# A change to a kernel

A Trainium2 kernel in Tile. Each change is traced through the code before it is run; then its result is given, and at the end why.

## The inputs

From the reference program:

~~~python
D_MODEL = 1024
BATCH = 1
SEQ = 256
DEPTH = 1
MIX_WIDTH = D_MODEL
S5_WIDTH = D_MODEL // 4
S5_GROUP_DIM = 16
S5_GROUPS = S5_WIDTH // S5_GROUP_DIM
S5_STATE = 64
SSD_INNER = MIX_WIDTH - S5_WIDTH
SSD_HEAD_DIM = 64
SSD_HEADS = SSD_INNER // SSD_HEAD_DIM
SSD_GROUPS = 4
SSD_HPG = SSD_HEADS // SSD_GROUPS
SSD_STATE = 128
SSD_CONV = 4
SSD_CHUNK = 128
SSD_CONV_DIM = SSD_INNER + 2 * SSD_GROUPS * SSD_STATE
IN_COLS = S5_WIDTH + SSD_INNER + SSD_CONV_DIM + SSD_HEADS
MEM_LEN = 256
XA_HEADS = 4
XA_HEAD_DIM = D_MODEL // XA_HEADS
D_FF = 256 * ((8 * D_MODEL // 3 + 255) // 256)
FFN_CONV = 3
NORM_EPS = 1e-6
DEPTH_2 = 2
N_MIXERS = 3
ROPE_THETA = 500000.0
BLOCK = 128
NEG_INF = -1e30
SWA_HEADS = 16
SWA_KV_HEADS = 4
SWA_HEAD_DIM = D_MODEL // SWA_HEADS
SWA_GROUP = SWA_HEADS // SWA_KV_HEADS
SWA_WINDOW = 128
SWA_ROT = SWA_HEAD_DIM // 4
RWKV_HEAD_DIM = 64
RWKV_HEADS = D_MODEL // RWKV_HEAD_DIM
RWKV_DECAY_LORA = 64
RWKV_A_LORA = 64
RWKV_GATE_LORA = 160
def setup_inputs(seed=0):
    out = dict(first_inputs(seed))
    for name, value in second_inputs(seed + 1).items():
        if name != "x":
            out[name + "_2"] = value
    return out
def setup_inputs(seed=0):
    import zlib
    import numpy as np
    out = dict(_drawn_inputs(seed))
    spreads = {}
    factors = {'s5_lambda_re': 200.0,
     's5_lambda_im': 3.067,
     's5_log_dt': 3.193,
     's5_b_re': 4.183,
     's5_b_im': 4.206,
     's5_c_re': 4.318,
     's5_c_im': 4.279,
     'ssd_conv_b': 3.603,
     'ssd_d': 4.634,
     'ssd_norm_w': 2.705,
     'xa_norm_w': 8.0,
     'mem_norm_w': 8.0,
     'ffn_norm_w': 3.228,
     'ffn_conv_b': 8.0,
     'swa_q_gain_2': 7.111,
     'swa_k_gain_2': 7.47,
     'swa_sinks_2': 8.0,
     'rwkv_w1_2': 4.171,
     'rwkv_w2_2': 4.148,
     'rwkv_lnx_b_2': 24.393,
     'ffn_conv_b_2': 3.328,
     'rwkv_lnx_w_2': 3.202}
    for name, (base, spread) in spreads.items():
        noise = np.random.default_rng([zlib.crc32(name.encode()), seed]).standard_normal(out[name].shape)
        drawn = base * np.exp(spread * noise) if base else spread * noise
        out[name] = __import__('jax').numpy.asarray(drawn.astype(out[name].dtype))
    for name, factor in factors.items():
        out[name] = (out[name] * factor).astype(out[name].dtype)
    return out
~~~

## The kernel

This version passes the check below. Parts that the changes do not touch are left out, as marked.

~~~python
import math
from itertools import chain
from contextlib import ExitStack
import numpy as np
import concourse.bass as bass
import concourse.tile as tile
from concourse import mybir
F32 = mybir.dt.float32
FR = mybir.dt.float32r
I32 = mybir.dt.int32
AF = mybir.ActivationFunctionType
ALU = mybir.AluOpType
AX = mybir.AxisListType
PSUM = bass.MemoryType.PSUM
T = 256
D = 1024
KD = 8
# ... lines 18 to 23 left out
        self.at = {}
# ... lines 25 to 33 left out
        self.at[name] = pieces
# ... lines 35 to 59 left out
WL = layout()
# ... lines 61 to 63 left out
        self.at = {}
    def add(self, name, *shape):
        size = int(np.prod(shape))
        self.at[name] = (self.n, shape)
# ... lines 68 to 194 left out
    def put(arr, name, a, rows=128):
        o, shape = LAYOUTS[arr].at[name]
        par[arr][:rows, o:o + int(np.prod(shape))] = np.asarray(a).reshape(rows, -1)
    def p(name, a, rows=128):
        put(next(n for n in ("par0", "par", "parm", "pars", "para") if name in LAYOUTS[n].at), name, a, rows)
    def p2(name, a, rows=128):
# ... lines 201 to 276 left out
        self.k, self.n, self.pool, self.tiles = k, n, pool or k.sp, []
# ... lines 278 to 288 left out
class K:
    def __init__(self, ctx, tc, I, O, dbg=None):
        self.tc, self.nc, self.I, self.O = tc, tc.nc, I, O
# ... lines 292 to 300 left out
        self.ident = self.p("ident")
        self.ones = self.p("ones")
    def open_psum(self, acc, ps):
        self.psum = ExitStack()
        enter = lambda n, b: self.psum.enter_context(self.tc.tile_pool(name=n, bufs=b, space=PSUM, reuse_waits="tile"))
        self.pa, self.pm = enter("pa", acc), enter("pm", ps)
# ... lines 307 to 312 left out
        self.rings, self.more, self.piece, self.raws = [(self.wp, 2)], None, 0, 2
# ... lines 314 to 322 left out
        self.rings, self.more, self.piece = [(self.wp, 2)], None, 0
    def more_weights(self, pieces):
        self.less_weights()
        self.more = self.tc.tile_pool(name="wm", bufs=1, side="right", reuse_waits="tile")
# ... lines 327 to 330 left out
        self.rings, self.more, self.piece = self.rings[:1], None, 0
# ... lines 332 to 341 left out
    def acc(self, shape=(128, 512), name="acc"):
        return self.pa.tile(list(shape), F32, tag="acc", name=name)
    def ps(self, shape=(128, 512), name="ps"):
        return self.pm.tile(list(shape), F32, tag="ps", name=name)
    def raw_tile(self):
        return self.wp.tile([128, 8, CW], F32, tag="raw", name="raw", bufs=self.raws)
    def raw(self, i, kt, k0=0):
        t = self.raw_tile()
        self.nc.sync.dma_start(t[:, :kt], self.I["wall"][i, :, k0 * CW:(k0 + kt) * CW].rearrange("p (k c) -> p k c", c=CW))
        return t
    def load(self, i, kt, low=None, k0=0, whole=False):
        nc = self.nc
        wp, pieces = self.rings[0 if self.piece < 2 else 1]
        self.piece = (self.piece + 1) % sum(n for _, n in self.rings)
        low = low or (nc.vector, nc.vector)
        raw = self.raw(i, kt, k0)
        out = []
        for k in range(0, kt, 4):
# ... lines 360 to 362 left out
            nc.scalar.copy(wh[:, :n], raw[:, k:k + n])
# ... lines 364 to 368 left out
    def weights(self, name, c, low=None, after=()):
        with ExitStack() as es:
            for i in after:
                es.enter_context(self.tc.issue_after(i.ins))
            return [w for i, _, kt in WL.at[name][c] for w in self.load(i, kt, low)]
    def mm3(self, ps, a, b, start, stop, shared=False):
        mm = self.nc.tensor.matmul
        mm(ps, a[0], b[0], start=start, stop=False, skip_group_check=shared)
        mm(ps, a[1], b[0], start=False, stop=False, skip_group_check=shared)
        mm(ps, a[0], b[1], start=False, stop=stop, skip_group_check=shared)
    def gemm_fm(self, name, xk, evac, pair=False, chunks=None, psum=None, ws=None):
        psum = psum or self.acc
        given = ws
        for c in chunks or range(len(WL.at[name])):
            ws = given or self.weights(name, c)
            both = psum() if pair else None
            for m in range(2):
                ps = both[:, m * T:(m + 1) * T] if pair else psum((128, T))
                for k, (wh, wl) in enumerate(ws):
                    cols = slice(m * 128, m * 128 + 128)
# ... lines 389 to 391 left out
            if pair:
                evac(c, both.rearrange("p (m t) -> p m t", t=T))
    def whole_fm(self, ws, x, evac):
        ps = self.acc((128, 2, T))
# ... lines 396 to 400 left out
    def whole_tm(self, ws, x, evac):
        ps = self.acc((128, 2, CW))
# ... lines 403 to 407 left out
    def piece_of(self, name, c):
        i, _, kt = WL.at[name][c][0]
        return self.raw(i, kt)
    def gemm_late(self, name, xk, evac, early, low=(None,) * 4, after=(), pair=False):
        ws, ps = {}, {}
        def part(c, ks, m):
            cols = slice(m * 128, m * 128 + 128)
            for k in ks:
                self.mm3(ps[c][:, m], tuple(w[:, cols] for w in ws[c][k]), xk(k), m == k == 0, k == KD - 1, True)
        for c in range(len(WL.at[name])):
            if c % 3 == 0:
                some = range(c, min(c + 3, len(WL.at[name])))
                for i in some:
                    ws[i] = self.weights(name, i, low[i], after if i == 3 else ())
                    ps[i] = self.acc((128, 2, T))
                for k in range(early):
                    for i in some:
                        for m in range(2):
                            part(i, (k,), m)
            for m in range(2):
                part(c, range(early, KD), m)
# ... lines 429 to 433 left out
    def gemm_tm(self, name, xk, evac, chunks=None, low=None, ahead=True):
        chunks = list(chunks or range(len(WL.at[name])))
# ... lines 436 to 438 left out
        for c, after in zip(chunks, chunks[1:] + [None]):
# ... lines 440 to 444 left out
            if len(w) <= KD:
                ps = self.acc((128, 2, CW))
            for h in range(2):
                p = ps[:, h] if len(w) <= KD else self.acc((128, CW))
# ... lines 449 to 456 left out
    def rsqrt(self, v, name, pool=None, y=None):
        nc = self.nc
        sp = pool or self.sp
        shape = list(v.shape)
# ... lines 461 to 465 left out
        for _ in range(3):
# ... lines 467 to 470 left out
    def split(self, x, h, l, g=None):
        nc = self.nc
        if g is None:
            nc.scalar.copy(h, x)
# ... lines 475 to 484 left out
        ps = self.ps((128, 2), "tsum") if out is None else out
# ... lines 486 to 490 left out
    def rstd(self, sums, n=D, eps=EPS, name="rs"):
# ... lines 492 to 494 left out
    def across(self, rs, name="rb", pool=None, copy=None):
        nc = self.nc
        dg = self.sp.tile([128, 2, 128], F32, tag="dg", name="dg", bufs=1)
        for h in range(2):
            nc.vector.tensor_scalar(dg[:, h], self.ident, rs[:, h:h + 1], None, op0=ALU.mult)
        ps = self.ps((128, T), "bc")
        nc.tensor.matmul(ps, self.ones, dg.rearrange("p a b -> p (a b)"), start=True, stop=True)
        rb = (pool or self.sp).tile([128, T], F32, tag=name, name=name, bufs=1)
        (copy or nc.scalar.copy)(rb, ps)
# ... lines 504 to 507 left out
        def put(m, ps=None):
# ... lines 509 to 527 left out
        V = self.nc.vector
        ps = self.ps((128, 4), "tsum")
# ... lines 530 to 536 left out
PLAN = {
# ... lines 538 to 549 left out
    'pfirst': 3,
    'mlow': 117,
    'xm': (0, 0, 0, 0, 0),
    'xe': 6,
    'qe': 4,
    'pq': 7,
    'tl': 1,
    'st': (1, 1, 1, 3, 1, 1, 1, 1),
    'rbp': 1,
    'se': 6,
    'psw': [3, 5],
    'f0': 1,
    'f1': 2,
    'ml': (8, 4, 8, 4, 4, 4),
    'fs': (3, 7),
    'kn': 6,
# ... lines 566 to 572 stand in the diff
    'e': {
        'bk00': 1, 'bk11': 0, 'ec0': 1, 'es01': 0, 'es10': 0, 'gl': 0, 'h00': 0, 'h04': 0, 'h05': 0, 'h06': 0,
        'h22': 0, 'ha0': 0, 'i100': 0, 'iz14': 1, 'iz15': 0, 'iz16': 0, 'ld11': 1, 'mv2': 1, 'na0': 1, 'pT010': 0,
        'pT110': 0, 'pT111': 1, 'pT301': 1, 'pu0000': 0, 'pu1000': 0, 'pu1110': 0, 'q82': 1, 'qT1': 1, 'qe11': 0,
        'qe41': 1, 'rl1': 0, 'rl2': 0, 'rl3': 1, 'ro1': 0, 'ro2': 0, 's20': 1, 's24': 0, 'sk10': 1, 'sk11': 1,
        'sm110': 1, 'sp0000': 0, 'sp1001': 1, 'sp1010': 2, 'sp1101': 1, 'su0010': 0, 'su0011': 0, 'sy001': 1,
        'vh00': 0, 'vl00': 0, 'wo2': 1, 'wo3': 2, 'xp10': 0, 'xt3': 0,
    },
}
class Tiles:
    def __init__(self, t):
        self.t = t
    def __getitem__(self, at):
        at = list(at)
        if isinstance(at[1], slice):
            n = (at[1].start + 4) % KD
            at[1] = slice(n, n + at[1].stop - at[1].start)
# ... lines 590 to 592 left out
def ch(name, default, *options):
    return options[PLAN["e"].get(name, default)]
class Mixer(K):
    def fetch(self, t, src):
        src = src.rearrange("(h p) d -> p h d", p=128)
        for i in range(4):
            w = slice(256 * i, 256 * i + 256)
            self.nc.sync.dma_start(t[:, :, w], src[:, :, w])
    def token_rstd(self, t):
        sums = self.sp.tile([128, 2, 2], F32, tag="xpart", name="xpart")
        for i in range(2):
            for h in range(2):
                self.nc.scalar.activation(self.acc((128, 512), "junk"), t[:, h, 512 * i:512 * i + 512], AF.Square,
# ... lines 606 to 609 left out
    def to_fm(self, t, m, psum):
        ps = psum((128, 2, T), "tp")
        for i in range(2):
            for h in range(2):
                c = (m + i) * 128
                self.nc.tensor.transpose(ps[:, i, h * 128:h * 128 + 128], t[:, h, c:c + 128], self.ident)
        return ps
    def start(self, pool):
# ... lines 618 to 626 left out
        idle = self.acc((128, 256), "idle")
        fill = lambda: nc.tensor.matmul(idle, z[:, :128], z, start=True, stop=True)
        for _ in range(PLAN["f0"]):
            fill()
        for m in range(0, KD, 2):
            ps = self.to_fm(t, m, self.ps)
            for _ in range(PLAN["f1"]):
# ... lines 634 to 640 left out
        for m, ps in enumerate(pss):
            ch(f"xT{m}", 0, nc.vector.tensor_copy, nc.scalar.copy)(xT[:, 2 * m:2 * m + 2], ps)
        return xT, xs, rs, rb, ws
    def s5_params(self, pl, tp):
        nc, V, G = self.nc, self.nc.vector, self.nc.gpsimd
        n = [0]
        def tl(shape=(128, 8), dt=F32, pl=tp):
            n[0] += 1
            return pl.tile(list(shape), dt, tag=f"s5p{n[0]}", name=f"s5p{n[0]}")
# ... lines 650 to 665 left out
        V.scalar_tensor_tensor(mag, tn, 1.0, den, op0=ALU.add, op1=ALU.mult)
        V.scalar_tensor_tensor(mag1, tn, 2.0, den, op0=ALU.mult, op1=ALU.mult)
# ... lines 668 to 704 left out
        fr = fre[:, :, None].to_broadcast([128, 8, 32])
        fi = fim[:, :, None].to_broadcast([128, 8, 32])
# ... lines 707 to 714 left out
        def late():
            ps = self.ps((128, 4, 128), "tp")
            for j, bb in enumerate((bbr, bbi)):
                for q in range(2):
                    nc.tensor.transpose(ps[:, 2 * j + q], bb[:, 4 * q:4 * q + 4].rearrange("p a b -> p (a b)"), self.ident)
            nc.scalar.copy(bt.rearrange("p j q n -> p (j q) n"), ps)
            G.tensor_scalar(nci, self.p("s5_ci"), -1.0, None, op0=ALU.mult)
        return mag, cs, sn, bt, nci, late
    def s5_tables(self, pl, up, cs, sn):
        V, G = self.nc.vector, self.nc.gpsimd
        C = pl.tile([128, 8, T], F32, tag="s5C", name="s5C")
        S = pl.tile([128, 8, T], F32, tag="s5S", name="s5S")
# ... lines 727 to 729 left out
        G.memset(S[:, :, 0:1], 0.0)
        c, s = cs, sn
        n = 1
        while n < T:
            cb = c[:, :, None].to_broadcast([128, 8, n])
            sb = s[:, :, None].to_broadcast([128, 8, n])
            t = u[:, :, :n]
            E = V if n in PLAN["tv"] else G
            t2 = w[:, :, :n] if n in PLAN["tv"] else t
            G.tensor_mul(C[:, :, n:2 * n], C[:, :, 0:n], cb)
            G.tensor_mul(t, S[:, :, 0:n], sb)
            G.tensor_sub(C[:, :, n:2 * n], C[:, :, n:2 * n], t)
            E.tensor_mul(S[:, :, n:2 * n], S[:, :, 0:n], cb)
            E.tensor_mul(t2, C[:, :, 0:n], sb)
            E.tensor_add(S[:, :, n:2 * n], S[:, :, n:2 * n], t2)
# ... lines 745 to 752 left out
        return C, S
    def s5(self, pl, out, uT, prm, tabs, ws):
        nc, V, G = self.nc, self.nc.vector, self.nc.gpsimd
        mag, _, _, bt, nci, _ = prm
        C, S = tabs
        cr = self.p("s5_cr")
        d = self.p("s5_d")
        def tl(name, bufs=2):
            return pl.tile([128, T], F32, bufs=bufs, tag=name, name=name)
        for q in range(2):
            py = self.py[:, q]
            for j in range(4):
                t = 4 * q + j
                rows = slice(32 * j, 32 * j + 32)
                pb = self.ps((128, 2, T), "s5pb")
                for i in range(2):
                    nc.tensor.matmul(pb[:, i], bt[rows, i, q], uT[rows, q], start=True, stop=True,
                                     tile_position=(32 * j, 0))
                w = [tl(f"s5w{i}") for i in range(4)]
                V.tensor_mul(w[0], pb[:, 0], C[:, t])
                V.tensor_mul(w[1], pb[:, 1], S[:, t])
                V.tensor_mul(w[2], pb[:, 1], C[:, t])
                V.tensor_mul(w[3], pb[:, 0], S[:, t])
                ch(f"s0{t}", 0, G, V).tensor_add(w[0], w[0], w[1])
                ch(f"s2{t}", 0, G, V).tensor_sub(w[2], w[2], w[3])
                g = w[1], w[3]
                mb = mag[:, t:t + 1].to_broadcast([128, T])
# ... lines 780 to 782 left out
                ch(f"h0{t}", 0, V, G).tensor_mul(h[0], g[0], C[:, t])
                V.tensor_mul(h[1], g[1], S[:, t])
                ch(f"h2{t}", 0, G, V).tensor_mul(h[2], g[1], C[:, t])
                (V if PLAN["hv"] >> t & 1 else G).tensor_mul(h[3], g[0], S[:, t])
                ch(f"hs{t}", 0, V, G).tensor_sub(h[0], h[0], h[1])
                ch(f"ha{t}", 0, G, V).tensor_add(h[2], h[2], h[3])
# ... lines 789 to 800 left out
        for m in range(2):
            ps = self.ps((128, T), "glu")
            cols = slice(m * 128, m * 128 + 128)
# ... lines 804 to 811 left out
    def ssd_dt(self, pl, xT, rs):
        nc, V, G = self.nc, self.nc.vector, self.nc.gpsimd
        H = 12
        def tl(name, shape=(128, 2, H)):
            return pl.tile(list(shape), F32, tag=name, name=name)
        w = tl("wdt", (128, 8, H))
        G.tensor_mul(w, self.p("w_dt"), self.p("g_mix")[:, :, None].to_broadcast([128, 8, H]))
        ps = self.ps((128, 2, H), "pdt")
# ... lines 820 to 827 left out
        V.tensor_scalar(z, e, 2.0, None, op0=ALU.add)
# ... lines 829 to 837 left out
        V.scalar_tensor_tensor(dt, x, 0.0, s, op0=ALU.max, op1=ALU.add)
# ... lines 839 to 841 left out
        V.scalar_tensor_tensor(da, dt, -1.0, a[:, None, :].to_broadcast([128, 2, H]), op0=ALU.mult, op1=ALU.mult)
        ps = self.ps((128, 3, H), "pacs")
# ... lines 844 to 851 left out
    def ssd(self, pl, xbc, sz, dts, sq, out):
        nc, V, G = self.nc, self.nc.vector, self.nc.gpsimd
        mm = nc.tensor.matmul
# ... lines 855 to 858 left out
        X, B, C = ([at(f"{n}{i}") for i in range(k)] for n, k in (("X", 6), ("B", 4), ("C", 4)))
# ... lines 860 to 863 left out
        V.tensor_scalar(half, gain, 0.5, None, op0=ALU.mult)
        cbs, sts, bts = {}, {}, {}
        def values(j):
            ps = self.ps((128, 2, 128), "tp")
            for c in range(2):
                nc.tensor.transpose(ps[:, c], X[j][:, c * 128:c * 128 + 128], self.ident)
            w = slice(j * 128, j * 128 + 128)
# ... lines 871 to 876 left out
            ps = self.ps((128, 128), "tp")
# ... lines 878 to 940 left out
    def mixer(self, kT, v):
        nc, V, G = self.nc, self.nc.vector, self.nc.gpsimd
        with ExitStack() as es:
# ... lines 944 to 984 left out
            with ExitStack() as on:
                tp = on.enter_context(self.tc.tile_pool(name="s5t", bufs=1, reuse_waits="tile"))
# ... lines 987 to 1071 left out
    def cross(self, xT, x, sq, kT, v):
        nc, V, G = self.nc, self.nc.vector, self.nc.gpsimd
        mem = self.mem
        rb = self.across(self.rstd(self.token_sums(sq)))
        for _ in range(PLAN["xm"][0]):
            next(mem, None)
        x2, sq2, keep = self.residual(xT, self.p("g_ffn"))
        with self.tc.tile_pool(name="xa", bufs=2, reuse_waits="tile") as pl:
            oh, ol = self.halves(tag="xo", pool=pl)
            def head(c, ps):
# ... lines 1082 to 1096 left out
                tp = self.ps((128, 2, T), "xat")
# ... lines 1098 to 1123 left out
    def ffn(self, n, x, rb, taps, put, early=None):
        nc, V = self.nc, self.nc.vector
        both = n > 0
        cw, cb = self.p(f"f{n}_w"), self.p(f"f{n}_b")
        with self.tc.tile_pool(name="ffn", bufs=2, reuse_waits="tile") as pl:
# ... lines 1129 to 1154 left out
        G = self.nc.gpsimd
        def one(name, shape, dt=F32):
# ... lines 1157 to 1161 left out
        G.tensor_copy(mb, self.p("mask"))
# ... lines 1163 to 1178 left out
    def swa(self, xT, x, scales, tables):
        nc, V, G = self.nc, self.nc.vector, self.nc.gpsimd
# ... lines 1181 to 1186 left out
        with self.tc.tile_pool(name="swa", bufs=2, reuse_waits="tile") as pl:
# ... lines 1188 to 1194 left out
            def head_norm(c, q):
# ... lines 1196 to 1207 left out
                E = ch(f"ro{c}", 0, V, G)
# ... lines 1209 to 1211 left out
            def put(c, h, ps):
# ... lines 1213 to 1227 left out
                if c < 4:
                    tp = self.ps((128, 2, T), "tp")
# ... lines 1230 to 1239 left out
                else:
# ... lines 1241 to 1244 left out
                    for n in range(0, 4, 2):
                        tp = self.ps((128, 2, T), "tp")
# ... lines 1247 to 1256 left out
            def unit(g, h):
                hq = slice(h * 128, h * 128 + 128)
                other = slice((1 - h) * 128, (1 - h) * 128 + 128)
# ... lines 1260 to 1262 left out
                for j in range(2):
                    ps = self.ps((128, 2, T), "sws")
                    s.append(ps)
                    nc.tensor.matmul(ps[:, :, other], idb, mb[:, h, None, :].to_broadcast([128, 2, 128]), start=True, stop=False,
                                     skip_group_check=True)
# ... lines 1268 to 1282 left out
                for m in range(2):
                    tp = self.ps((128, 4, 128), "swt")
                    for j in range(4):
                        nc.tensor.transpose(tp[:, j], p[:, j, m * 128:m * 128 + 128], self.ident)
                    ch(f"pT{g}{h}{m}", m, nc.scalar.copy, V.tensor_copy)(pT[:, m], tp)
# ... lines 1288 to 1294 left out
                V.tensor_mul(ot, o, sm[:, :, None].to_broadcast([128, 4, 64]))
                for j in range(2):
                    nc.tensor.transpose(po[:, 1, j], ot[:, 2 * j:2 * j + 2].rearrange("p a d -> p (a d)"), self.ident)
                self.split(po[:, 1], oh[:, 2 * g:2 * g + 2, hq], ol[:, 2 * g:2 * g + 2, hq])
            live = []
            def step(n=1):
                for _ in range(n):
# ... lines 1302 to 1304 left out
            self.gemm_tm("qkv", lambda k: (x[0][:, k], x[1][:, k]), put, chunks=[4, 5, 0, 1, 2, 3], low=ch("wq", 0, (V, G), (V, V), (G, G)))
# ... lines 1306 to 1310 left out
            self.gemm_late("so", lambda k: (oh[:, k], ol[:, k]), keep, PLAN["se"], [ch(f"wo{i}", 0, (V, V), (V, G), (G, G)) for i in range(4)])
# ... lines 1312 to 1315 left out
    def rwkv(self, xT, sq):
        nc, V, G = self.nc, self.nc.vector, self.nc.gpsimd
        mm = nc.tensor.matmul
# ... lines 1319 to 1321 left out
        def one(name, shape, dt=F32):
            return pl.tile(list(shape), dt, tag=name, name=name)
# ... lines 1324 to 1335 left out
        def piece(name, c):
            i, _, kt = WL.at[name][c][0]
            return self.raw(i, kt)
        def products(ps, w, x, m):
            for k in range(KD):
                mm(ps, w[:, k, m * 128:m * 128 + 128], x[:, k], start=k == 0, stop=k == KD - 1)
# ... lines 1342 to 1349 left out
        with self.tc.tile_pool(name="rm", bufs=1, reuse_waits="tile") as pm:
# ... lines 1351 to 1370 left out
            def first_mix(i):
# ... lines 1372 to 1382 left out
                while live or m < KD:
# ... lines 1384 to 1386 left out
                    for _ in range(2):
# ... lines 1388 to 1393 left out
            fill = lambda: mm(idle, self.ident, xT[:, 5], start=True, stop=True)
            for _ in range(PLAN["fs"][0]):
                fill()
            with self.tc.manual_schedule(engines={mybir.EngineType.DVE}):
                sums = self.token_sums(sq)
                with self.tc.issue_after(self.after_sums.ins):
                    for _ in range(PLAN["fs"][1]):
                        fill()
                rb = self.across(self.rstd(sums), copy=V.tensor_copy)
# ... lines 1403 to 1406 left out
            ws = [piece("rk", c) for c in range(2)]
            ps = [self.acc((128, 2, T)) for _ in range(2)]
            for k in range(KD):
                for c in range(2):
                    for m in range(2):
                        mm(ps[c][:, m], ws[c][:, k, m * 128:m * 128 + 128], xk[:, k], start=m == k == 0, stop=k == KD - 1, skip_group_check=True)
            sqs = []
            for c in range(2):
                nc.scalar.copy(kT[:, 2 * c:2 * c + 2], ps[c].rearrange("p (m t) -> p m t", t=T) if len(ps[c].shape) == 2 else ps[c])
                sqs += [square(j, pm) for j in (2 * c, 2 * c + 1)]
            for c in range(2):
                w, ps = piece("rr", c), self.acc((128, 2, T))
                for m in range(2):
                    products(ps[:, m], w, mixes[0], m)
                nc.scalar.copy(rT[:, 2 * c:2 * c + 2], ps)
# ... lines 1422 to 1424 left out
            for m, (t, i) in enumerate(((tw, 1), (ta, 4))):
                ps = self.acc((128, T))
# ... lines 1427 to 1429 left out
        def rest(pool):
            for name, i, dst in (("rk", 2, kT), ("rr", 0, rT)):
                sqs = []
                for c in (2, 3):
# ... lines 1434 to 1436 left out
                    nc.scalar.copy(dst[:, 2 * c:2 * c + 2], ps)
                    if name == "rk":
                        sqs += [square(j, pool) for j in (2 * c, 2 * c + 1)]
                    yield
                if name == "rk":
# ... lines 1442 to 1449 left out
            for c in range(4):
# ... lines 1451 to 1453 left out
                nc.scalar.copy(vT[:, 2 * c:2 * c + 2], ps)
# ... lines 1455 to 1457 left out
        def pool(b, name, on=None):
            return (on or ctx[b]).enter_context(self.tc.tile_pool(name=f"{name}{b}", bufs=1, side=side[b], reuse_waits="tile"))
        def interleave(first, second=iter(()), each=1, after=1):
            for n, _ in enumerate(first, 1):
                if n % after == 0:
                    for _ in range(each):
                        next(second, None)
            for _ in second:
                pass
        S0 = self.rwkv_tiles(pool(0, "rc"), 0)
        def repool(acc, ps):
            self.psum.close()
            self.open_psum(acc, ps)
# ... lines 1471 to 1473 left out
        with ExitStack() as on:
            interleave(rest(self.wp), self.rwkv_inverse(pool(0, "rs", on), S0, self.acc, 0), each=3)
# ... lines 1476 to 1479 left out
        on = ExitStack()
        scan1, n1, count = None, 0, PLAN["es"]
        next(scan0)
        def prepare():
            for _ in self.rwkv_products(pool(1, "re", on), S1, 1, R, krT, kT, rT, tw, ta):
                yield PLAN["e2"][0]
            on.close()
            for _ in self.rwkv_inverse(pool(1, "rs", on), S1, self.acc, 1):
# ... lines 1488 to 1495 left out
        for n, _ in enumerate(scan0):
# ... lines 1497 to 1508 left out
        for c in range(4):
# ... lines 1510 to 1512 left out
            nc.scalar.copy(ws[c][0], raw)
            ch(f"rl{c}", 0, V, G).tensor_sub(ws[c][1], raw, ws[c][0].bitcast(F32))
        interleave(scan1,
                   chain(self.rwkv_gate(pn, 0, kT, vT, gg, g2), self.rwkv_norm(pn, 0, rT, kT, vT, oh, ol, self.acc, self.acc),
# ... lines 1517 to 1519 left out
        norm = self.rwkv_norm(pn, 1, rT, kT, vT, oh, ol, self.ps, self.acc)
        for _ in range(PLAN["ng"]):
# ... lines 1522 to 1525 left out
        pss = [self.ps((128, 2, T), "ro") for _ in range(4)]
        def part(c, m, w, k0):
            for k in range(4):
                a, x = tuple(v[:, k, m * 128:m * 128 + 128] for v in w), (oh[:, k0 + k], ol[:, k0 + k])
                for i, (u, v) in enumerate(((0, 0), (1, 0), (0, 1))):
                    mm(pss[c][:, m], a[u], x[v], start=k0 + m + k + i == 0, stop=k0 > 0 and k == 3 and i == 2, skip_group_check=True)
        for c in range(4):
            for m in range(2):
                part(c, m, ws[c], 0)
        self.open_weights()
        x2, sq2, keep = self.residual(xT, P("g_ch")[:, 1])
        for c in range(4):
            w = self.load(WL.at["ro"][c][0][0], 4, k0=4, low=ch(f"ro{c}", 0, (G, G), (V, V)), whole=True)
            for m in range(2):
                part(c, m, w, 4)
# ... lines 1541 to 1545 left out
        ps = psum((128, 2, 8), "hsum")
# ... lines 1547 to 1550 left out
    def head_rows(self, pool, r, name, psum):
        n = r.shape[2]
        ps = psum((n, T), "hrow")
        for h in range(2):
            self.nc.tensor.transpose(ps[:, h * 128:h * 128 + 128], r[:, h], self.ident)
        t = pool.tile([n, T], F32, tag=name, name=name)
        self.nc.scalar.copy(t, ps)
        return t
    def rwkv_tiles(self, pool, b):
        def tl(name, shape):
            return pool.tile(list(shape), F32, tag=name, name=name)
        return {
            "SA": [[tl(f"SA{d}{j}", (128, 2, 4, 128)) for j in range(4)] for d in range(2)],
            "AB": tl("AB", (128, 2, 32, 64)),
# ... lines 1565 to 1567 left out
    def rwkv_products(self, pool, S, b, R, krT, kT, rT, tw, ta):
        nc, V, G = self.nc, self.nc.vector, self.nc.gpsimd
        mm = nc.tensor.matmul
        P = self.p
        C = 64
        E5 = math.exp(-0.5)
        m0 = 4 * b
        def tl(name, shape, bufs=1):
            return pool.tile(list(shape), F32, tag=name, name=name, bufs=bufs)
        w2 = tl("w2", (128, 2, 512))
        w = self.I["wall"][WL.at["wa2"][0][0][0]].rearrange("p (k c) -> p k c", c=D)
        nc.sync.dma_start(w2, w[:, :, 512 * b:512 * b + 512])
        kkr = self.head_rows(pool, R["kkr"][b], "kkrow", self.ps)
        nkk, c1, c0, hw, ha, half = (R[n] for n in ("nkk", "c1", "c0", "hw", "ha", "half"))
        rs = tl("rst", (128, 4, 64))
        G.memset(rs, 1.0)
        G.memset(rs[:, :, 0:1], 0.0)
        lo, hi = slice(0, 64), slice(64, 128)
# ... lines 1586 to 1608 stand in the diff
                ch(f"bt{b}{h}", 0, nc.scalar.copy, V.tensor_copy)(S["BT"][d][j][:, h], tp)
        pending = []
        Es = [tl(f"E{i}", (128, 4, C + 1)) for i in range(2)]
        for E in Es:
            G.memset(E[:, :, 0:1], 1.0)
        for j in range(4):
            m = m0 + j
            ps = self.acc((128, T), "hbc")
            mm(ps, P("hot", 8)[:, j], kkr, start=True, stop=True)
            kkn = krT[:, KD]
            V.scalar_tensor_tensor(kkn, kT[:, m], nkk[:, m:m + 1], ps, op0=ALU.mult, op1=ALU.mult)
            kds = []
            for d in range(2):
                ps = (self.ps if b else self.acc)((128, 2, T))
                kb, th = tl("kb", (128, 2, T), 3), []
                for i, (x, bias) in enumerate(((tw, hw), (ta, ha))):
                    mm(ps[:, i], w2[:, i, j * 128:j * 128 + 128], x[:, d], start=True, stop=True)
                    t = kb[:, 1] if i else tl("th0", (128, T), 2)
# ... lines 1627 to 1629 left out
                kind = ch(f"ld{b}{d}", 0, None, G, V)
                if kind:
                    kind.tensor_scalar(ld, ld, -0.5 * E5, -0.5 * E5, op0=ALU.mult, op1=ALU.add)
                else:
                    nc.scalar.activation(ld, ld, AF.Identity, scale=-0.5 * E5, bias=half)
                nc.scalar.activation(kb[:, 0], kb[:, 1], AF.Identity, scale=c1[:, m:m + 1], bias=c0[:, m:m + 1])
                nc.scalar.activation(kb[:, 1], kb[:, 1], AF.Identity, scale=-0.5, bias=R["nhalf"])
                V.tensor_tensor_scan(ld, rs.rearrange("p a b -> p (a b)"), ld, 0.0, op0=ALU.mult, op1=ALU.add)
                c = c4(ld)
                E = Es[d]
                nc.scalar.activation(E[:, :, at], c, AF.Exp)
                nc.scalar.activation(ld, ld, AF.Exp, scale=-1.0)
                En = c
                ch(f"ec{b}", 0, G.tensor_copy, nc.scalar.copy)(S["EC"][:, d, :, j], E[:, :, C])
                kr, kk = krT[:, KD:KD + m + 2:m + 1], krT[:, (m + 4) % KD:KD + 1:KD - (m + 4) % KD]
# ... lines 1645 to 1657 stand in the diff
                both = lambda a: a[:, :, None, :].to_broadcast([128, 4, 2, C])
                V.tensor_mul(BK.rearrange("p c (s t) -> p c s t", t=C)[:, :, ::2], both(c4(kb[:, 0])), both(En))
                kd = kb[:, 0]
                kds.append(kd)
                if pending:
                    back(*pending.pop())
                pending.append((d, j, BK))
                yield
            G.tensor_add(kds[0], kds[0], kds[1][:, ::-1])
            G.tensor_mul(kT[:, m], kds[0], rT[:, m])
        back(*pending.pop())
    def rwkv_inverse(self, pool, S, small, b):
        nc, V, G = self.nc, self.nc.vector, self.nc.gpsimd
        mm = nc.tensor.matmul
        N = S["AB"][:, 0]
        self.ib = b
        def tl(name):
            return pool.tile([128, 32, 32], F32, tag=name, name=name)
        X, Z, T1 = tl("X"), tl("Z"), tl("T1")
        lower = T1.rearrange("p a b -> p (a b)")
        nc.sync.dma_start(lower, self.I["lower"].to_broadcast([128, 1024]))
# ... lines 1679 to 1682 left out
        for s in range(1, 31):
            n = 31 - s
            z = Z[:, s + 1:, :s]
            ch(f"iz{self.ib}{s // 5}", 0, V, G).tensor_mul(z, X[:, s + 1:, s:s + 1].to_broadcast([128, n, s]), X[:, s:s + 1, :s].to_broadcast([128, n, s]))
# ... lines 1687 to 1692 left out
        both = [(slice(64 * h, 64 * h + 32), slice(64 * h + 32, 64 * h + 64)) for h in range(2)]
        copies = nc.scalar.copy, V.tensor_copy
        for _, r2 in both:
            G.tensor_copy(N[r2, :, 32:], N[r2, :, :32])
        for g0 in (0, 16):
            ps = small((128, 16, 32), "rW")
            for g in range(g0, g0 + 16):
                for r1, r2 in both:
                    mm(ps[r2, g - g0], N[r1, g, 32:], T1[r1, g], start=True, stop=True)
            for (_, r2), copy in zip(both, copies):
                copy(T1[r2, g0:g0 + 16], ps[r2])
        for g0 in (0, 16):
            ps = small((128, 16, 32), "rW")
            for g in range(g0, g0 + 16):
                for r1, r2 in both:
                    mm(ps[r1, g - g0], T1[r2, g], N[r2, g, 32:], start=True, stop=True)
            for (r1, _), copy in zip(both, copies):
                copy(N[r1, g0:g0 + 16, 32:], ps[r1])
        for _, r2 in both:
            G.memset(N[r2, :, :32], 0.0)
    def rwkv_scan(self, pool, S, b, vT, yT):
        nc, V, G = self.nc, self.nc.vector, self.nc.gpsimd
        mm = nc.tensor.matmul
        C = 64
        m0 = 4 * b
        lo, hi = slice(0, 64), slice(64, 128)
        both = ((0, lo), (1, hi))
        ring = [self.acc if b else self.ps]
        TT, AR, EC = S["AB"][:, 0], S["AB"][:, 1], S["EC"]
        ident = self.ident
        first = pool("rx")
        def tl(name, shape):
            return first.tile(list(shape), F32, tag=name, name=name)
# ... lines 1726 to 1728 left out
        for d in range(2):
            G.memset(W[d][0][lo, :, 0], 0.0)
            G.memset(W[d][0][hi, :, 1], 0.0)
            G.memset(PU[d][lo, :, 1], 0.0)
            G.memset(PU[d][hi, :, 0], 0.0)
        def values(d, i):
# ... lines 1735 to 1739 left out
            for j in range(4):
                mm(ps[hi, j, 0], x[:, j], ident[:, lo], start=True, stop=True)
                mm(ps[lo, j, 1], x[:, j], ident[:, hi], start=True, stop=True)
            w = W[d][i % 2]
            ch(f"vl{b}{d}", 0, nc.scalar.copy, V.tensor_copy)(w[hi, :, 0], ps[hi, :, 0])
            ch(f"vh{b}{d}", 0, nc.scalar.copy, V.tensor_copy)(w[lo, :, 1], ps[lo, :, 1])
# ... lines 1746 to 1749 left out
        def finish(i, yp):
            for d in range(2):
                for j in range(4):
                    mm(yp[d][:, j], PU[d][:, j].rearrange("p h c -> p (h c)"), AR[:, 16 * d + 4 * j + i], start=False, stop=True,
                       skip_group_check=True)
                t0 = C * i if d == 0 else C * (3 - i)
                y = yT[:, m0:m0 + 4, t0:t0 + C]
                if d == 1:
                    y = y[:, :, ::-1]
                if i < 2:
                    ch(f"sy{b}{d}{i}", 0, nc.scalar.copy, V.tensor_copy)(y, yp[d])
                else:
                    V.tensor_add(y, y, yp[d])
        for i in range(4):
            last = i == 3
            if b and i == 1:
                ring[0] = self.ps
            t1, yp, mp = [None, None], [None, None], [None, None]
# ... lines 1768 to 1785 stand in the diff
                    for h, rows in both:
                        mm(t1[d][rows, 1, j], TT[:, 16 * d + 4 * j + i], PU[d][:, j, h], start=True, stop=True)
            for d in range(2):
                w, up = W[d][i % 2], t1[d][:, 1]
                for h, rows in both:
                    ch(f"su{b}{d}{h}{i // 2}", 0, nc.scalar.copy, V.tensor_copy)(w[rows, :, h], up[rows])
            for d in range(2):
                w = W[d][i % 2]
                for h, rows in both:
                    ch(f"sp{b}{d}{h}{i // 2}", b, nc.scalar.copy, V.tensor_copy, G.tensor_copy)(PU[d][rows, :, h], w[rows, :, h])
                if not last:
                    mp[d] = ring[0]((128, 4, C), "rM")
                    if i > 0:
                        mm(mp[d], ident, MC[d], start=True, stop=False, skip_group_check=True)
            yield
            for d in range(2):
                w = W[d][i % 2]
                if not last:
                    ec = EC[:, d, i, :, None].to_broadcast([128, 4, C])
                    for j in range(4):
                        for h, rows in both:
                            mm(mp[d][rows, j], S["BT"][d][j][:, h, i], w[:, j, h], start=i == 0 and j == 0, stop=True, skip_group_check=True)
                    nxt = W[d][(i + 1) % 2]
                    for h, rows in both:
                        V.tensor_mul(nxt[rows, :, h], mp[d][rows], ec[rows])
            yield
            finish(i, yp)
# ... lines 1813 to 1815 left out
            if i < 2:
                for d in range(2):
                    for h, rows in both:
                        ch(f"sm{b}{d}{h}", b, nc.scalar.copy, V.tensor_copy, G.tensor_copy)(MC[d][rows], W[d][(i + 1) % 2][rows, :, h])
    def rwkv_gate(self, pl, b, rk, vT, gg, g2):
        nc, V, G = self.nc, self.nc.vector, self.nc.gpsimd
        mm = nc.tensor.matmul
        P = self.p
        for m in range(4 * b, 4 * b + 4):
            bl = pl.tile([128, 128], F32, tag="rkb", name="rkb", bufs=2)
            G.tensor_scalar(bl, P("block"), P("r_k")[:, m:m + 1], None, op0=ALU.mult)
            pb = self.acc((128, 2, T), "gate")
            mm(pb[:, 0], bl, rk[:, m], start=True, stop=True)
            for k in range(2):
                mm(pb[:, 1], g2[:, k, m * 128:m * 128 + 128], gg[:, k], start=k == 0, stop=k == 1)
            V.tensor_mul(rk[:, m], pb[:, 0], vT[:, m])
            V.scalar_tensor_tensor(rk[:, m], rk[:, m], P("ln_b")[:, m:m + 1], pb[:, 1], op0=ALU.add, op1=ALU.mult)
            kind = ch(f"gv{b}", 0, None, V)
            if kind:
                V.tensor_scalar(vT[:, m], pb[:, 1], P("ln_w")[:, m:m + 1], None, op0=ALU.mult)
            else:
                nc.scalar.activation(vT[:, m], pb[:, 1], AF.Copy, scale=P("ln_w")[:, m:m + 1])
            yield
    def rwkv_norm(self, pl, b, yT, rk, vT, oh, ol, psum, small):
        nc, V = self.nc, self.nc.vector
        mm = nc.tensor.matmul
        P = self.p
        def tl(name, shape, bufs=1):
            return pl.tile(list(shape), F32, tag=name, name=name, bufs=bufs)
        cent = tl("cent", (128, 128))
        V.scalar_tensor_tensor(cent, P("block"), -1.0 / 64, self.ident, op0=ALU.mult, op1=ALU.add)
        yc, sqs = [], []
        for j in range(4):
            m = 4 * b + j
            ps = psum((128, T), "gnc")
            mm(ps, cent, yT[:, m], start=True, stop=True)
            s = tl("gns", (128, T), 4)
            nc.scalar.activation(s, ps, AF.Square)
            ch(f"ny{b}", 0, V.tensor_copy, nc.scalar.copy)(yT[:, m], ps)
# ... lines 1855 to 1858 left out
        rows = self.head_rows(pl, self.rsqrt(v, "gnr", pl), "gnrow", small)
        yield
        for j in range(4):
            m = 4 * b + j
            ps = small((128, T), "hbc")
            mm(ps, P("hot", 8)[:, j], rows, start=True, stop=True)
            y = vT[:, m]
            ch(f"nm{b}", 0, self.nc.gpsimd, V).tensor_mul(y, y, yT[:, m])
            V.tensor_mul(y, y, ps)
            ch(f"na{b}", 0, V, self.nc.gpsimd).tensor_add(y, y, rk[:, m])
            self.split(y, oh[:, m], ol[:, m])
            yield
    def run(self):
        nc = self.nc
        pool = lambda n: self.tc.tile_pool(name=n, bufs=1, reuse_waits="tile")
        with pool("kv") as kv:
# ... lines 1875 to 1877 left out
            with pool("pmix") as self.parm:
                self.open_psum(3, 4)
                with self.tc.tile_pool(name="py", bufs=1, space=PSUM) as py:
# ... lines 1881 to 1908 left out
        if PLAN["tl"]:
            def early():
                for m in range(KD):
                    tp = self.ps((128, 2, 128), "tp")
                    for h in range(2):
                        nc.tensor.transpose(tp[:, h], xT[:, m, h * 128:h * 128 + 128], self.ident)
                    nc.scalar.copy(out[:, :, m * 128:m * 128 + 128], tp)
# ... lines 1916 to 1923 left out
        else:
            def last(m, ps):
                nc.vector.tensor_add(xT[:, m], xT[:, m], ps)
                tp = self.ps((128, 2, 128), "tp")
                for h in range(2):
                    nc.tensor.transpose(tp[:, h], xT[:, m, h * 128:h * 128 + 128], self.ident)
                nc.scalar.copy(out[:, :, m * 128:m * 128 + 128], tp)
# ... lines 1931 to 1936 left out
def body(tc, I, O, dbg=None):
# ... lines 1938 to 1944 left out
    I = {k[3:]: nc.dram_tensor(k, v.shape, mybir.dt.from_np(v.dtype), kind="ExternalInput").ap() for k, v in arrays.items()}
# ... lines 1946 to 1950 left out
~~~

## The check

Each version is built for the chip and then run in the instruction-level simulator with its race detector on. The run must end, and the outputs must be finite and agree with the reference within bounds. A version can fail by a data race, a semaphore race, a deadlock, NaN or inf, wrong values, a read of memory that it has not written, or a refusal by the build. The simulator fills memory that was never written with NaN and refuses most reads of bytes that still belong to an earlier tile. Tile gives a tile its slot at its first write; tiles of one tag take their slots in the order in which the code first writes them, while other ready work may be reordered; a deadlock over slots is found when the kernel is built. The race detector takes semaphore waits and drains, with what follows from them, as order. Queue order serves between TensorE's matmuls and transposes, except in the row-tile case below; on another engine it does not order a compute instruction's write after an earlier compute instruction's read, whatever the distance. It also counts as data races, when nothing orders them, two engines on one PSUM bank and 32-partition quadrant, reads included; two matmuls from different row tiles of one tiling mode into one bank and quadrant; and two Pool instructions in which different Q7 cores both read or both write the same 16 partitions, the cores being counted from each operand's start partition. A wait on an engine's compute instruction covers its earlier compute instructions. Most reads of SBUF or PSUM bytes last written under another tensor's name are refused, padding included.

## Change 1, to the kernel above

~~~diff
--- before.py
+++ after.py
@@ -566,7 +566,6 @@
     'p1': (6, 2),
     'eg': (2, 3),
     'ng': 5,
-    'kz': (1, 1),
     'es': 4,
     'e2': (1.0, 0.35),
     'g1': 1,
@@ -1586,23 +1585,21 @@
         c4 = lambda a: a.rearrange("p (c t) -> p c t", t=C)
         at = slice(1, C + 1)
         mask = P("tri")
-        kz = PLAN["kz"][b]
         def back(d, j, BK):
             SA = S["SA"][d][j]
             g0 = 16 * d + 4 * j
-            for h, rows, other in ((0, lo, hi), (1, hi, lo)):
+            pk, pb = (self.acc((128, 4, 2 * C), "rA") for _ in range(2))
+            for q in range(4):
+                for rows, other, k0 in ((lo, hi, 2 * C), (hi, lo, 0)):
+                    mm(pk[other, q], BK[rows, q, k0:k0 + C], SA[rows, 0, q], start=True, stop=True)
+                    mm(pb[rows, q], BK[rows, q, C:2 * C], SA[rows, 0, q], start=True, stop=True)
+            V.tensor_mul(SA[:, 1], pk, mask[:, None, :].to_broadcast([128, 4, 2 * C]))
+            V.tensor_mul(S["AB"][:, 1, g0:g0 + 4], pb[:, :, C:], mask[:, None, C:].to_broadcast([128, 4, C]))
+            nc.scalar.copy(S["AB"][:, 0, g0:g0 + 4], pb[:, :, :C])
+            for h, rows in ((0, lo), (1, hi)):
                 w = slice(C, 3 * C) if h == 0 else slice(0, 2 * C)
-                ps = self.acc((128, 4, 2 * C), "rA")
-                for q in range(4):
-                    rk = slice(0, 128) if kz else rows
-                    mm(ps[:, q], BK[rk, q, w], SA[rk, h, q], start=True, stop=True)
-                V.tensor_mul(SA[other, h], ps[other], mask[other, None, :].to_broadcast([64, 4, 2 * C]))
-                ab = S["AB"][rows, 1, g0:g0 + 4]
-                V.tensor_mul(ab, ps[rows, :, C:], mask[rows, None, C:].to_broadcast([64, 4, C]))
-                q1, q2 = slice(64 * h, 64 * h + 32), slice(64 * h + 32, 64 * h + 64)
-                copy = ch(f"nv{b}{h}", int((b, h) == (0, 1)), nc.scalar.copy, V.tensor_copy)
-                copy(S["AB"][q1, 0, g0:g0 + 4], ps[q1, :, :C])
-                copy(S["AB"][q2, 0, g0:g0 + 4, :32], ps[q2, :, 32:C])
+                q2 = slice(64 * h + 32, 64 * h + 64)
+                nc.scalar.copy(S["AB"][q2, 0, g0:g0 + 4, :32], pb[q2, :, 32:C])
                 tp = self.acc((128, 3, C), "rT")
                 for q in range(3):
                     nc.tensor.transpose(tp[:, q], BK[rows, q, w], self.ident[rows, rows])
@@ -1645,13 +1642,8 @@
                 if d:
                     kr, kk = kr[:, :, ::-1], kk[:, :, ::-1]
                 SA = S["SA"][d][j]
-                if kz:
-                    ch(f"z0{b}", 0, G, V).memset(SA[hi, 0], 0.0)
-                    ch(f"z1{b}", 0, G, V).memset(SA[lo, 1], 0.0)
-                for h, rows in ((0, lo), (1, hi)):
-                    e = E[rows]
-                    e = bass.AP(tensor=e.tensor, offset=e.offset, ap=[list(e.ap[0]), [1, 2], [C + 1, 4], [1, C]])
-                    V.tensor_mul(SA[rows, h].rearrange("p c (s t) -> p s c t", t=C), kr[rows].rearrange("p s (c t) -> p s c t", t=C), e)
+                e = bass.AP(tensor=E.tensor, offset=E.offset, ap=[list(E.ap[0]), [1, 2], [C + 1, 4], [1, C]])
+                V.tensor_mul(SA[:, 0].rearrange("p c (s t) -> p s c t", t=C), kr.rearrange("p s (c t) -> p s c t", t=C), e)
                 V.tensor_mul(kb, kb, kk)
                 BK = tl("BK", (128, 4, 3 * C), 2)
                 V.tensor_mul(BK[:, :, C:2 * C], c4(kb[:, 1]), En)
@@ -1768,18 +1760,24 @@
             for d in range(2):
                 w = W[d][i % 2]
                 t1[d] = ring[0]((128, 2, 4, C), "rPU")
-                for j in range(4):
-                    for h, rows in both:
-                        mm(t1[d][rows, 0, j], S["SA"][d][j][:, h, i, 0:C], w[:, j, h], start=True, stop=True)
+                for part in (1, 0):
+                    for j in range(4):
+                        for h, rows in both:
+                            x = both[h ^ part][1]
+                            mm(t1[d][rows, 0, j], S["SA"][d][j][x, part, i, 0:C], w[x, j, h], start=part == 1 and j == 0, stop=part == 0,
+                               skip_group_check=True)
                 for h, rows in both:
                     ch(f"pu{b}{d}{h}{i // 2}", 0, nc.scalar.copy, V.tensor_copy)(PU[d][rows, :, h], t1[d][rows, 0])
             yield
             for d in range(2):
                 w = W[d][i % 2]
                 yp[d] = ring[0]((128, 4, C), "rY")
-                for j in range(4):
-                    for h, rows in both:
-                        mm(yp[d][rows, j], w[:, j, h], S["SA"][d][j][:, h, i, C:], start=j == 0, stop=False, skip_group_check=True)
+                for part in (1, 0):
+                    for j in range(4):
+                        for h, rows in both:
+                            x = both[h ^ part][1]
+                            mm(yp[d][rows, j], w[x, j, h], S["SA"][d][j][x, part, i, C:], start=part == 1 and j == 0, stop=False,
+                               skip_group_check=True)
             yield
             for d in range(2):
                 for j in range(4):
~~~

### Trace

1. The diff, hunk by hunk.
- Hunk 1 drops the `'kz'` entry of `PLAN`.
- Hunk 2 (`back`) replaces one "rA" tile per head by two `acc` tiles, `pk` and `pb`, each (128, 4, 128) fp32. They are filled by 64-row matmuls from `BK[rows]` and `SA[rows, 0]`. It writes `SA[:, 1]`, `AB[:, 1]` and `AB[:, 0]` over all 128 partitions, then rewrites `AB[q2, 0, ..., :32]`.
- Hunk 3 removes the memsets of `SA[hi, 0]` and `SA[lo, 1]` and merges two `tensor_mul` calls into one that writes `SA[:, 0]`.
- Hunk 4 (`rwkv_scan`) splits each 128-row matmul into `t1[d]` and `yp[d]` into two 64-row matmuls, `part` 1 then 0, accumulating in PSUM.

2. Hunk 1. The only printed readers of `kz` are the lines removed in hunks 2 and 3. The "z0", "z1" and "nv" keys do not occur in `PLAN["e"]`. Nothing dangles.

3. Hunk 3, layout. Before, `SA[rows, h]` held the scaled `kr` of head h, and `SA[other, h]` was later filled with masked products. Now `SA[:, 0]` holds the scaled `kr` of both heads, head 0 on partitions 0-63 and head 1 on 64-127. The hand-built pattern keeps `E.ap[0]` as the partition step. Its later steps 1, 65 and 1 reach at most 1 + 3·65 + 63 = 259, inside a row of 4·65 = 260 elements. Both SBUF inputs start at partition 0. `SA[:, 0]` is written whole here and `SA[:, 1]` whole in `back`, so the removed memsets leave no unwritten byte for the scan.

4. Hunk 2, values. `BK` has columns [k | b | k], written through `[:, :, ::2]` and `C:2*C`. The old head 0 window was `C:3C`, so output partitions lo came from b and hi from k at `2C`. The old head 1 window was `0:2C`, so lo came from k at 0 and hi from b. The new lines give `pk[hi]` from `k0 = 2C` with rows lo, `pk[lo]` from `k0 = 0` with rows hi, and `pb[rows]` from `C:2C`. This matches the old `ps[other]` and `ps[rows]`. Every matmul has `start=True, stop=True` and nothing accumulates, so cleared bits harm nothing.

5. Hunk 2, banks and row tiles. Each of `pk` and `pb` is 4·128·4 = 2048 bytes, one bank. One trip q:
- rows lo (row tile at 0) writes `pk[64:128]`, quadrants 2-3, and `pb[0:64]`, quadrants 0-1.
- rows hi (row tile at 64) writes `pk[0:64]`, quadrants 0-1, and `pb[64:128]`, quadrants 2-3.
Do two row tiles meet in one bank and quadrant? For every q from 0 to 3, each quadrant pair of each bank is written by a single row tile. The pair of tiles keeps them apart.

6. Hunk 2, slots and readers. `pk` and `pb` are live together, then `tp` follows. The `ps` tile and the "hbc" tile of the caller have all their readers traced before `back` runs. The `acc` depth at this point is set by `repool` calls that are left out. `pb` is read by VectorE and by ScalarE on the same quadrants, and Tile serializes two engines on one bank within a tensor. The wide `nc.scalar.copy` now also fills `AB[q2, 0, :, 32:]`, which `G.tensor_copy(N[r2, :, 32:], N[r2, :, :32])` overwrites later. The narrow copy rewrites `AB[q2, 0, :, :32]` after the wide one on the same engine, a write-after-write that Tile tracks. The final contents equal the old ones.

7. Hunk 4, operands for `t1[d]`. `x = both[h ^ part][1]`:
- part 1, h 0: x = hi, output `t1[lo, 0, j]`, operand `SA[hi, 1]`, the masked k product of head 0.
- part 1, h 1: x = lo, output `t1[hi, 0, j]`, operand `SA[lo, 1]`.
- part 0, h 0: x = lo, output `t1[lo, 0, j]`, operand `SA[lo, 0]`.
- part 0, h 1: x = hi, output `t1[hi, 0, j]`, operand `SA[hi, 0]`.
The two parts sum to the old contraction over 128 partitions of `SA[:, h]` with `w[:, j, h]`.

8. Hunk 4, accumulation bits. `start` holds at part 1, j 0, for both heads, each on its own quadrant pair. The Trainium skill, "PSUM — Partial Sum Buffer", states that a first matmul clears the written-bits of its bank on the quadrants it writes, and that later matmuls overwrite where the bit is clear and add where it is set. So j 1 to 3 of part 1 overwrite columns 64-255, and part 0 adds on columns 0-255. The later `t1[d][rows, 1, j]` matmuls restart the bank and write columns 256-511 on their own. For `yp[d]` the same order holds, and `finish` adds on set bits. In program order the sums would be right.

9. Hunk 4, row tiles on `t1[d]`. The tile is 2·4·64·4 = 2048 bytes, one bank. The Trainium skill, "TensorE: Matmul & The Clock Gate", states that the row tile follows the operands' start partition and that matmuls in different row groups run concurrently. Order of the 16 matmuls for i 0, d 0:
- no. 1: row tile 64, quadrants 0-1, columns 0-63.
- no. 2: row tile 0, quadrants 2-3, columns 0-63.
- no. 7 (part 1, j 3, h 0): row tile 64, quadrants 0-1, columns 192-255.
- no. 8: row tile 0, quadrants 2-3, columns 192-255.
- no. 9 (part 0, j 0, h 0): row tile 0, quadrants 0-1, columns 0-63.
- no. 10: row tile 64, quadrants 2-3.
- no. 16: row tile 64, quadrants 2-3, columns 192-255.
Quadrants 0-1 of this bank are written by row tile 64 (nos. 1, 3, 5, 7) and then by row tile 0 (nos. 9, 11, 13, 15), all of shape 64 by 64 and hence one tiling mode. Quadrants 2-3 see the reverse.

10. Does anything order no. 9 after no. 7? No instruction of another engine stands between the two parts in the printed loop, and no wait or drain is written there. Between TensorE matmuls into one tile, with no other engine's access between them, Tile gives queue order only, and the check does not accept queue order across row tiles of one tiling mode in one bank and quadrant. A wait of no. 9 for `SA[lo, 0]` or `w[lo]` refers to VectorE, ScalarE or Pool writers that do not depend on nos. 1 to 7, so it carries no order. `skip_group_check=True` lifts only the group check. The PSUM page of the Trainium skill lists two TensorE writes from different row tiles of one tiling mode into one bank and quadrant as a collision. The old code contracted all 128 rows in one matmul and had no second row tile. This is a data race.

11. `yp[d]` repeats the pattern: `yp[d][lo, j]` is written from x = hi in part 1 and from x = lo in part 0, in one bank, with nothing between. It is a second race of the same kind, one stage later.

12. Weighing. Hunks 1 to 3 close on layout, written bytes and banks, apart from the `acc` depth, which is left out. Values and accumulation bits in hunk 4 are consistent, so no wrong number or NaN comes earlier. The row-tile conflict on `t1[0]` at i 0 of the first scan follows from the printed indices and holds on every schedule. The forecast is that the race detector stops the run there, at the first part 0 matmul.

Verdict before the run: it fails with a data race (chance of passing: 6 in 100).

### Result

The version failed with a data race.

~~~text
PsumBankConflict: PSUM bank conflict (core 0): PE WRITE(rPU_9826) and the earlier PE WRITE(rPU_9826) both use PSUM bank 6, partitions 0-31, and nothing orders them: the earlier instruction is PE instruction #5634 and engine PE is only synchronized with PE instructions through #5625. PSUM collision: two Tensor Engine matmuls from different row tiles (stationary operands at SBUF partitions 64 and 0, tiling mode 64x64) write the same PSUM bank quadrant (partitions 0-63 and 0-63) without ordering. The PE array runs different row tiles of one tiling mode concurrently; on trn2 this is NRT error 1004 (PSUM_COLLISION) at 4 or more fp32 columns per matmul and silently wrong sums at 1-2 columns.
Prior Instruction I-9833 :  PE Matmult out=[dt.float32@rPU_9826_set+192:[[512, 64], [1, 64]]] in=[dt.float32@W00_9723_set+33152:[[512, 64], [1, 64]], dt.float32@SA03_8779_set+66048:[[1024, 64], [1, 64]]] start_tensor_calc=False stop_tensor_calc=False tile_size=(64, 64) tile_position=(64, 0) 
Current Instruction I-9835 :  PE Matmult wait:S[Pool_49]>=233 out=[dt.float32@rPU_9826_set:[[512, 64], [1, 64]]] in=[dt.float32@W00_9723_set:[[512, 64], [1, 64]], dt.float32@SA00_8776_set:[[1024, 64], [1, 64]]] start_tensor_calc=False stop_tensor_calc=True tile_size=(64, 64) tile_position=(0, 0) 
~~~

## Why change 1 failed

Another version passed the same check. Against the failing version (the hunks that bear on the fault; one other is left out):

~~~diff
--- before.py
+++ after.py
@@ -1590,19 +1590,26 @@
             g0 = 16 * d + 4 * j
             pk, pb = (self.acc((128, 4, 2 * C), "rA") for _ in range(2))
             for q in range(4):
-                for rows, other, k0 in ((lo, hi, 2 * C), (hi, lo, 0)):
-                    mm(pk[other, q], BK[rows, q, k0:k0 + C], SA[rows, 0, q], start=True, stop=True)
-                    mm(pb[rows, q], BK[rows, q, C:2 * C], SA[rows, 0, q], start=True, stop=True)
-            V.tensor_mul(SA[:, 1], pk, mask[:, None, :].to_broadcast([128, 4, 2 * C]))
+                for rows, other in ((lo, hi), (hi, lo)):
+                    mm(pk[other, q], BK[rows, q, :C], SA[rows, 0, q], start=True, stop=True)
+                    mm(pb[rows, q], BK[rows, q, C:], SA[rows, 0, q], start=True, stop=True)
+            Q = tl("SQ", (128, 4, 2 * C), 2 - b)
+            V.tensor_mul(Q, pk, mask[:, None, :].to_broadcast([128, 4, 2 * C]))
             V.tensor_mul(S["AB"][:, 1, g0:g0 + 4], pb[:, :, C:], mask[:, None, C:].to_broadcast([128, 4, C]))
             nc.scalar.copy(S["AB"][:, 0, g0:g0 + 4], pb[:, :, :C])
+            nc.sync.dma_start(SA[hi, 1], SA[hi, 0])
+            nc.sync.dma_start(SA[lo, 1], Q[lo])
+            nc.sync.dma_start(SA[hi, 0], Q[hi])
             for h, rows in ((0, lo), (1, hi)):
-                w = slice(C, 3 * C) if h == 0 else slice(0, 2 * C)
                 q2 = slice(64 * h + 32, 64 * h + 64)
                 nc.scalar.copy(S["AB"][q2, 0, g0:g0 + 4, :32], pb[q2, :, 32:C])
                 tp = self.acc((128, 3, C), "rT")
                 for q in range(3):
-                    nc.tensor.transpose(tp[:, q], BK[rows, q, w], self.ident[rows, rows])
+                    if h:
+                        nc.tensor.transpose(tp[:, q], BK[rows, q], self.ident[rows, rows])
+                    else:
+                        for x, k0 in ((hi, 0), (lo, C)):
+                            mm(tp[x, q], BK[rows, q, k0:k0 + C], self.ident[rows, rows], start=True, stop=True)
                 ch(f"bt{b}{h}", 0, nc.scalar.copy, V.tensor_copy)(S["BT"][d][j][:, h], tp)
         pending = []
         Es = [tl(f"E{i}", (128, 4, C + 1)) for i in range(2)]
@@ -1760,24 +1766,18 @@
             for d in range(2):
                 w = W[d][i % 2]
                 t1[d] = ring[0]((128, 2, 4, C), "rPU")
-                for part in (1, 0):
-                    for j in range(4):
-                        for h, rows in both:
-                            x = both[h ^ part][1]
-                            mm(t1[d][rows, 0, j], S["SA"][d][j][x, part, i, 0:C], w[x, j, h], start=part == 1 and j == 0, stop=part == 0,
-                               skip_group_check=True)
+                for j in range(4):
+                    for h, rows in both:
+                        mm(t1[d][rows, 0, j], S["SA"][d][j][:, h, i, 0:C], w[:, j, h], start=True, stop=True)
                 for h, rows in both:
                     ch(f"pu{b}{d}{h}{i // 2}", 0, nc.scalar.copy, V.tensor_copy)(PU[d][rows, :, h], t1[d][rows, 0])
             yield
             for d in range(2):
                 w = W[d][i % 2]
                 yp[d] = ring[0]((128, 4, C), "rY")
-                for part in (1, 0):
-                    for j in range(4):
-                        for h, rows in both:
-                            x = both[h ^ part][1]
-                            mm(yp[d][rows, j], w[x, j, h], S["SA"][d][j][x, part, i, C:], start=part == 1 and j == 0, stop=False,
-                               skip_group_check=True)
+                for j in range(4):
+                    for h, rows in both:
+                        mm(yp[d][rows, j], w[:, j, h], S["SA"][d][j][:, h, i, C:], start=j == 0, stop=False, skip_group_check=True)
             yield
             for d in range(2):
                 for j in range(4):
~~~

The split contraction in `rwkv_scan` causes it. `x = both[h ^ part][1]` feeds `t1[d][lo, 0, j]` from partition 64 in part 1 and from partition 0 in part 0. `rPU` is 2·4·64·4 = 2048 bytes, one bank. The message names the pair: `SA03`, output offset +192 in `rPU`, tile (64, 0), the matmul of part 1, j 3, h 0, and `SA00`, output offset 0, tile (0, 0), the matmul of part 0, j 0, h 0. The second waits only on `Pool_49`, and PE is synchronized through #5625 while the first is #5634. The rule, from the message and the Trainium skill, "PSUM — Partial Sum Buffer": two row tiles of one tiling mode may not write one bank and quadrant unordered, whatever the columns. The passing kernel was safe because it contracts `[:, h, i, 0:C]` over 128 rows, a single row tile. The repair restores that form for `t1[d]` and `yp[d]`, and three `dma_start` calls rebuild the per-head layout of `SA`. That is a cure: the second row tile is gone from both banks. The same `yp[d]` race is not run. A chip would be harmed: the skill and the message both give error 1004 at 4 or more fp32 columns, and these matmuls write 64.

The trace in hindsight. The forecast was right. Steps 9 and 10 decided it: they name nos. 7 and 9, the pair in the message, with row tiles 64 and 0 at columns 192 and 0. The result settles the doubt of step 6 in part: the kernel built, so the left-out `acc` depth holds `pk` and `pb` together. Step 10's point about foreign waits is confirmed, since the `Pool_49` wait gave no order. Step 2 rested on printed readers of `kz` only. Step 11's `yp[d]` race is not run; the passing version removes it. The sums of steps 7 and 8 are not run.

To carry over. When a 128-row matmul is split into 64-row parts that accumulate in PSUM, list for each part the operands' start partition and the output bank and quadrant. Two start partitions in one tiling mode on one bank and quadrant need a wait or an explicit drain between them, or separate tiles, since TensorE queue order does not cover them.
